# A change to a kernel

A Trainium2 kernel in Tile. Each change is traced through the code before it is run; then its result is given, and at the end why.

## The inputs

From the reference program:

~~~python
D_MODEL = 2048
BATCH = 1
SEQ = 256
DEPTH = 2
N_EVEN = (DEPTH + 1) // 2
N_ODD = DEPTH // 2
RMS_EPS = 1e-6
NEG_BIG = -1e30
MLSTM_WIDTH = D_MODEL // 2
MLSTM_HEADS = 4
MLSTM_DV = MLSTM_WIDTH // MLSTM_HEADS
MLSTM_DK = MLSTM_DV // 2
MLSTM_CHUNK = 64
F_BIAS_INIT = 3.0
RNN_WIDTH = D_MODEL // 2
RNN_BLOCKS = 8
RNN_BLOCK = RNN_WIDTH // RNN_BLOCKS
CONV_WIDTH = 4
CONV_LEFT = 2
RGLRU_C = 8.0
IN_SIZES = (MLSTM_HEADS * MLSTM_DK,
            MLSTM_HEADS * MLSTM_DK,
            MLSTM_WIDTH,
            MLSTM_WIDTH,
            4 * MLSTM_HEADS,
            RNN_WIDTH,
            RNN_WIDTH)
IN_SPLITS = tuple(sum(IN_SIZES[:i + 1]) for i in range(len(IN_SIZES) - 1))
D_IN = sum(IN_SIZES)
ATTN_HEADS = 16
ATTN_DH = D_MODEL // ATTN_HEADS
DILATED_PATTERNS = ((128, 1), (512, 4), (2048, 16))
ATTN_BLOCK = 64
ALIBI_MAX_BIAS = 8.0
D_FF = ((8 * D_MODEL + 3 * 256 - 1) // (3 * 256)) * 256
kernel_name = 'hybrid_mlstm_rglru_dilated_encoder'
def setup_inputs(seed: int = 0) -> dict:
    key = jax.random.key(seed)
    ks = jax.random.split(key, 24)
    f32 = jnp.float32
    nrm = lambda k, shape, scale: scale * jax.random.normal(k, shape, f32)
    gain = lambda k, shape: 1.0 + nrm(k, shape, 0.02)
    gate_offset = jnp.repeat(jnp.array([0.0, F_BIAS_INIT, 0.0, F_BIAS_INIT], f32), MLSTM_HEADS)
    u = jax.random.uniform(ks[10], (N_EVEN, 2, RNN_WIDTH), f32, minval=0.9, maxval=0.999)
    a0 = u ** (1.0 / RGLRU_C)
    lam = jnp.log(a0) - jnp.log1p(-a0)
    return {
        'x': nrm(ks[0], (BATCH, SEQ, D_MODEL), 1.0),
        'e_norm': gain(ks[1], (N_EVEN, D_MODEL)),
        'e_w_in': nrm(ks[2], (N_EVEN, D_MODEL, D_IN), D_MODEL ** -0.5),
        'e_gate_b': gate_offset + nrm(ks[3], (N_EVEN, 4 * MLSTM_HEADS), 0.5),
        'e_conv_w': nrm(ks[4], (N_EVEN, CONV_WIDTH, RNN_WIDTH), 0.5),
        'e_conv_b': nrm(ks[5], (N_EVEN, RNN_WIDTH), 0.02),
        'e_rg_wa': nrm(ks[6], (N_EVEN, 2, RNN_BLOCKS, RNN_BLOCK, RNN_BLOCK), RNN_BLOCK ** -0.5),
        'e_rg_ba': nrm(ks[7], (N_EVEN, 2, RNN_WIDTH), 0.02),
        'e_rg_wx': nrm(ks[8], (N_EVEN, 2, RNN_BLOCKS, RNN_BLOCK, RNN_BLOCK), RNN_BLOCK ** -0.5),
        'e_rg_bx': nrm(ks[9], (N_EVEN, 2, RNN_WIDTH), 0.02),
        'e_rg_lam': lam,
        'e_head_g': gain(ks[11], (N_EVEN, MLSTM_WIDTH)),
        'e_w_out': nrm(ks[12], (N_EVEN, D_MODEL, D_MODEL), D_MODEL ** -0.5),
        'o_norm': gain(ks[13], (N_ODD, D_MODEL)),
        'o_w_qkv': nrm(ks[14], (N_ODD, D_MODEL, 3 * D_MODEL), D_MODEL ** -0.5),
        'o_w_o': nrm(ks[15], (N_ODD, D_MODEL, D_MODEL), D_MODEL ** -0.5),
        'f_norm': gain(ks[16], (DEPTH, D_MODEL)),
        'f_w1': nrm(ks[17], (DEPTH, D_MODEL, D_FF), D_MODEL ** -0.5),
        'f_w3': nrm(ks[18], (DEPTH, D_MODEL, D_FF), D_MODEL ** -0.5),
        'f_w2': nrm(ks[19], (DEPTH, D_FF, D_MODEL), D_FF ** -0.5),
        'final_norm': gain(ks[20], (D_MODEL,)),
    }
def setup_inputs(seed=0):
    import zlib
    import numpy as np
    out = dict(_drawn_inputs(seed))
    spreads = {}
    factors = {'e_rg_ba': 8.0,
     'e_rg_bx': 8.0,
     'e_head_g': 6.744,
     'o_norm': 7.309,
     'f_norm': 3.014,
     'final_norm': 2.882}
    for name, (base, spread) in spreads.items():
        noise = np.random.default_rng([zlib.crc32(name.encode()), seed]).standard_normal(out[name].shape)
        drawn = base * np.exp(spread * noise) if base else spread * noise
        out[name] = __import__('jax').numpy.asarray(drawn.astype(out[name].dtype))
    for name, factor in factors.items():
        out[name] = (out[name] * factor).astype(out[name].dtype)
    return out
~~~

## The kernel

This version passes the check below. Parts that the changes do not touch are left out, as marked.

~~~python
from contextlib import ExitStack
import numpy as np
import concourse.bass as bass
import concourse.tile as tile
from concourse import mybir
from concourse._compat import with_exitstack
F32 = mybir.dt.float32
F32R = mybir.dt.float32r
AF = mybir.ActivationFunctionType
ALU = mybir.AluOpType
PSUM = bass.MemoryType.PSUM
D = 2048
S = 256
P = 128
KB = D // P
CW = 512
NCD = D // CW
MH = 4
DK = 128
DV = 256
RB = 8
AH = 16
DH = 128
UPS = ((0, 3), (3, 6), (6, 9), (9, 11))
SEVEN = (1, 2, 3)
EPS = 1e-6
BIG = 1e30
G_E, G_F0, G_O, G_F1 = 0, 16, 32, 48
C_W, C_B = 64, 96
C_BA, C_BX, C_LAM, C_HG = 104, 120, 136, 152
C_N = 160
RAW_BUFS = 3
SPLIT_BUFS = 4
AHEAD = 3
SLOTS = 8
SLOT = 2112
EV_BUFS = 10
M4_BUFS = 6
CONC = 3
LAG = 1
WARM = 9
RS0 = 9
ORDER = "v0 x0 x1 q0 v1 q1 o0 o1 g0 g1"
class Chunk:
    def __init__(self, evac):
        self.acc = None
        self.ext = None
        self.small = False
        self.at_once = getattr(evac, "at_once", False)
        self.evac = evac
@with_exitstack
def trunk_kernel(ctx: ExitStack, tc: tile.TileContext, a, out):
    nc = tc.nc
    V, A, PE, GP, SP = nc.vector, nc.scalar, nc.tensor, nc.gpsimd, nc.sync
    const = ctx.enter_context(tc.tile_pool(name="const", bufs=1))
    rawp = ctx.enter_context(tc.tile_pool(name="rawp", bufs=RAW_BUFS))
    whp = ctx.enter_context(tc.tile_pool(name="whp", bufs=SPLIT_BUFS))
    wlp = ctx.enter_context(tc.tile_pool(name="wlp", bufs=SPLIT_BUFS))
    evp = ctx.enter_context(tc.tile_pool(name="evp", bufs=EV_BUFS))
    s8p = ctx.enter_context(tc.tile_pool(name="s8p", bufs=SLOTS))
    m4p = ctx.enter_context(tc.tile_pool(name="m4p", bufs=M4_BUFS))
    rbp = ctx.enter_context(tc.tile_pool(name="rbp", bufs=2))
    smp = ctx.enter_context(tc.tile_pool(name="smp", bufs=6))
    accp = ctx.enter_context(tc.tile_pool(name="accp", bufs=4, space=PSUM))
    tpp = ctx.enter_context(tc.tile_pool(name="tpp", bufs=2, space=PSUM))
    mxp = ctx.enter_context(tc.tile_pool(name="mxp", bufs=2, space=PSUM))
    ctx.enter_context(tc.manual_schedule())
    def slot(shape, dt=F32, name="s8"):
        t = s8p.tile([P, SLOT], dt, tag="s8", name=name)
        n = int(np.prod(shape))
        v = t[:, :n]
        if len(shape) == 1:
            return v
        pat = {2: "p (a b) -> p a b", 3: "p (a b c) -> p a b c", 4: "p (a b c d) -> p a b c d"}[len(shape)]
        return v.rearrange(pat, **dict(zip("abcd"[1:], shape[1:])))
    def m4(shape, name="m4", dt=F32):
        t = m4p.tile([P, 1024], dt, tag="m4", name=name)
        n = int(np.prod(shape))
        return t[:, :n].rearrange("p (a b) -> p a b", b=shape[1])
    def ev(name="ev"):
        return evp.tile([P, CW], F32, tag="ev", name=name)
    def tp(name="tp"):
        return tpp.tile([P, 2, 256], F32, tag="tp", name=name)
    def mx(name="mx"):
        return mxp.tile([P, CW], F32, tag="mx", name=name)
    held = {"mx": False}
    def lag():
        for _ in range(LAG):
            yield
    def take():
        while held["mx"]:
            yield
        held["mx"] = True
    def give():
        held["mx"] = False
    def sm(n, name="sm"):
        t = smp.tile([P, 32], F32, tag="sm", name=name)
        return t[:, :n]
    def bcast(ap_dram, n):
        return bass.AP(tensor=ap_dram.tensor, offset=ap_dram.offset, ap=[[0, P], [1, n]])
    gbias = const.tile([P, 16], F32, name="gbias")
    half = const.tile([P, 16], F32, name="half")
    cpk = const.tile([P, 192], F32, name="cpk")[:, :C_N]
    cst = const.tile([P, 3, P], F32, name="cst")
    ehr = const.tile([MH, MH, P], F32R, name="ehr")
    ident, upper, lower = cst[:, 0, :], cst[:, 1, :], cst[:, 2, :]
    ones = const.tile([P, P], F32, name="ones")
    xT = const.tile([P, KB, 2, S], F32R, name="xT")
    hgh = const.tile([P, 16], F32, name="hgh")[:, :RB]
    def transpose(o, i, n=P):
        PE.transpose(o, i, ident[:n, :n])
    def power(dst, src, n):
        GP.tensor_tensor(dst, src, half[:, :n], op=ALU.pow)
    items = []
    steps = []
    x_in = {}
    def load_xT(k0, n):
        i, r = divmod(k0, 8)
        if i not in x_in:
            x_in[i] = slot((8, S), name="xin")
        SP.dma_start(x_in[i][:, r:r + n, :], a["xT"][:, k0:k0 + n, :])
    def use_xT(kb):
        src = x_in[kb // 8][:, kb % 8, :]
        g = cpk[:, G_E + kb:G_E + kb + 1]
        A.mul(xT[:, kb, 0, :], src, g)
        V.scalar_tensor_tensor(
            xT[:, kb, 1, :], src, g, xT[:, kb, 0, :].bitcast(F32), op0=ALU.mult, op1=ALU.subtract
        )
    def wload(src, n):
        def load(t):
            if n < 4:
                m = 2 if n else 1
                for k in range(0, 4, m):
                    load_xT(4 * n + k, m)
                    SP.dma_start(t[:, k:k + m, :], src[:, k:k + m, :])
                return
            SP.dma_start(t, src)
        return load
    loaded = {}
    pos = {"load": 0, "split": 0}
    def emit_load():
        i = pos["load"]
        if i < len(items):
            t = rawp.tile([P, 4, CW], F32, tag="raw", name="raw")
            items[i](t)
            loaded[i] = t
            pos["load"] += 1
    splits = {}
    sums = {}
    def weight_sums(it):
        w = loaded[it]
        b11, b12, b21, b22 = (w[:, i::2, 256 * j:256 * j + 256] for i in range(2) for j in range(2))
        t1, t2, t4 = ts = [ev("ws").rearrange("p (a b) -> p a b", a=2) for _ in range(3)]
        V.tensor_tensor(t1, b12, b11, op=ALU.subtract)
        V.tensor_tensor(b12, b22, b12, op=ALU.subtract)
        V.tensor_tensor(t2, b22, t1, op=ALU.subtract)
        V.tensor_tensor(t4, b21, t2, op=ALU.subtract)
        sums[it] = []
        for t in ts:
            f = m4((4, 256), "wf", F32R).rearrange("p (i a) b -> p i a b", i=2)
            A.copy(f[:, 0], t)
            V.tensor_tensor(f[:, 1], t, f[:, 0].bitcast(F32), op=ALU.subtract)
            sums[it].append(f)
    def emit_split(s):
        st = steps[s]
        it = st["item"]
        if st["seven"] and st["half"] == 0:
            weight_sums(it)
        raw = loaded[it][:, 2 * st["half"]:2 * st["half"] + 2, :]
        hi = whp.tile([P, 2, CW], F32R, tag="wh", name="wh")
        lo = wlp.tile([P, 2, CW], F32R, tag="wl", name="wl")
        for k in (0, 1) if s < 2 else (slice(0, 2),):
            if s < 2:
                use_xT(2 * s + k)
            elif s < KB // 2:
                use_xT(2 * s)
                use_xT(2 * s + 1)
            A.copy(hi[:, k], raw[:, k])
            V.tensor_tensor(lo[:, k], raw[:, k], hi[:, k].bitcast(F32), op=ALU.subtract)
        splits[s] = (hi, lo)
        if st["seven"]:
            splits[s] = (hi, lo, [t[:, :, st["half"]] for t in sums[it]])
            if st["last_half"]:
                sums.pop(it)
        if st["last_half"]:
            loaded.pop(it)
            emit_load()
    def add_unit(src, ch, kb0, first, last, act, seven=None):
        items.append(wload(src, len(items)))
        it = len(items) - 1
        for h in range(2):
            steps.append({
                "item": it, "half": h, "last_half": h == 1, "ch": ch, "kb": kb0 + 2 * h, "act": act,
                "first": first and h == 0, "last": last and h == 1, "wide": False, "before": None, "seven": seven,
            })
    def add_chunk(src, n_kg, act, evac, kgs=None):
        ch = Chunk(evac)
        for j, kg in enumerate(kgs or range(n_kg)):
            add_unit(src[kg], ch, 4 * kg, j == 0, j == n_kg - 1, act)
        return ch
    def add_blocks(units):
        for i in range(0, len(units), 2):
            pair = []
            for src, act, evac in units[i:i + 2]:
                items.append(wload(src, len(items)))
                pair.append((len(items) - 1, Chunk(evac), act))
            for h in range(2):
                for it, ch, act in pair:
                    steps.append({
                        "item": it, "half": h, "last_half": h == 1, "ch": ch, "kb": 8 * h, "act": act,
                        "first": h == 0, "last": h == 1, "wide": True, "before": None, "seven": None,
                    })
    urgent, queue, active = [], [], []
    def advance(lst):
        for g in list(lst):
            try:
                next(g)
            except StopIteration:
                lst.remove(g)
    def run_tasks():
        advance(urgent)
        while queue and len(active) < CONC:
            active.append(queue.pop(0))
        advance(active)
    flags = set()
    def until(flag):
        n = 0
        while flag not in flags:
            run_tasks()
            n += 1
            assert n < 10000, flag
    def narrow(st, hi, lo, toks):
        for j in range(2):
            x2 = st["act"](st["kb"] + j)
            f, e = st["first"] and j == 0, st["last"] and j == 1
            for t in toks:
                xh, xl = (x2[:, i, t * P:(t + 1) * P] for i in range(2))
                acc = st["ch"].acc[t]
                PE.matmul(acc, xh, hi[:, j, :], start=f, stop=False)
                PE.matmul(acc, xh, lo[:, j, :], start=False, stop=False)
                PE.matmul(acc, xl, hi[:, j, :], start=False, stop=e)
    def seven_products(st, hi, lo, ts):
        ch = st["ch"]
        a1, a2 = (st["act"](st["kb"] + j) for j in range(2))
        sf = st["seven"](st["kb"])
        if ch.ext is None:
            ch.ext = [accp.tile([P, CW], F32, tag="acc", name="ext") for _ in range(2)]
            ch.opened = set()
        (c0, c1), (e0, e1) = ch.acc, ch.ext
        def a(x, t):
            return x[:, 0, t * P:(t + 1) * P], x[:, 1, t * P:(t + 1) * P]
        def sa(k):
            return sf[:, k, 0, :], sf[:, k, 1, :]
        def b(j, n):
            return hi[:, j, n * 256:n * 256 + 256], lo[:, j, n * 256:n * 256 + 256]
        def tb(k):
            return ts[k][:, 0, :], ts[k][:, 1, :]
        todo = [
            (a(a1, 0), b(0, 0), e0, 0), (sa(0), tb(0), e0, 1), (sa(1), tb(1), e1, 0), (sa(2), b(0, 1), e1, 1),
            (a(a2, 0), b(1, 0), c0, 0), (sa(3), b(1, 1), c0, 1), (a(a2, 1), tb(2), c1, 0),
        ]
        for (xh, xl), (wh, wl), dst, n in ([todo[k] for k in (1, 0, 3, 2, 5, 4, 6)] if st["last"] else todo):
            o = dst[:, n * 256:n * 256 + 256]
            new = dst is not c0 and dst is not c1 and id(dst) not in ch.opened
            ch.opened.add(id(dst))
            end = st["last"] and n == 0
            PE.matmul(o, xh, wh, start=new, stop=False)
            PE.matmul(o, xh, wl, start=False, stop=False)
            PE.matmul(o, xl, wh, start=False, stop=end)
    def emit_step(s):
        st = steps[s]
        if st["before"]:
            st["before"]()
        for f in range(s, min(s + AHEAD + 1, len(steps))):
            if f not in splits and f >= pos["split"]:
                emit_split(f)
                pos["split"] = f + 1
        ch = st["ch"]
        hi, lo, *ts = splits.pop(s)
        if ch.acc is None:
            if ch.small:
                ch.acc = [mx("acc") for _ in range(2)]
            else:
                ch.acc = [accp.tile([P, CW], F32, tag="acc", name="acc") for _ in range(1 if st["wide"] else 2)]
        if st["wide"]:
            acc = ch.acc[0]
            wh, wl = (w.rearrange("p a (b f) -> p (a b) f", f=P) for w in (hi, lo))
            for j in range(8):
                x2 = st["act"](st["kb"] + j)
                f, e = st["first"] and j == 0, st["last"] and j == 7
                PE.matmul(acc, wh[:, j, :], x2.rearrange("p a b -> p (a b)"), start=f, stop=False)
                PE.matmul(acc[:, :S], wl[:, j, :], x2[:, 0, :], start=False, stop=e)
        elif st["seven"]:
            seven_products(st, hi, lo, *ts)
        else:
            narrow(st, hi, lo, (0, 1))
        run_tasks()
        if st["last"]:
            g = ch.evac(ch)
            if ch.at_once:
                next(g, None)
            urgent.append(g)
    def act_x(kb):
        return xT[:, kb]
    cur = {}
    def split2(dst, src):
        A.copy(dst[:, 0, :], src)
        V.tensor_tensor(dst[:, 1, :], src, dst[:, 0, :].bitcast(F32), op=ALU.subtract)
    def join(acc, dst):
        A.copy(dst, acc[:, S:])
        V.tensor_tensor(dst, acc[:, :S], dst, op=ALU.add)
    def rstd_rows(r):
        dg = ev("dg")
# ... lines 314 to 318 left out
        ps = mx("rbp")
        for t in range(2):
            PE.matmul(ps[:, t * P:(t + 1) * P], ones, dg[:, t * P:(t + 1) * P], start=True, stop=True)
        yield
        rb = rbp.tile([P, S], F32, tag="rb", name="rb")
# ... lines 324 to 326 left out
    def norm_evac(n, gains, ssq, xt, last=False):
        def gen(ch):
# ... lines 329 to 332 left out
            for t in range(2):
                j = ev("sqj")
                A.activation(j, xs[t], AF.Square, accum_out=ssq[:, t, n:n + 1])
            ch.acc = None
            if last:
                yield
                for t in range(2):
                    V.tensor_tensor(xs[t], xs[t], cur["fg"][:, n * CW:(n + 1) * CW], op=ALU.mult)
                if n == NCD - 2:
                    cur["part"] = const.tile([P, 2], F32, name="ssq_part")
                    V.tensor_reduce(cur["part"], ssq[:, :, :NCD - 1], axis=mybir.AxisListType.X, op=ALU.add)
                    V.tensor_scalar(cur["part"], cur["part"], D * EPS, None, op0=ALU.add)
                return
            yield
            for p in range(2):
                if p and n < NCD - 1:
                    yield
                ps = tp("nT")
                for k in range(2):
                    f0 = (2 * p + k) * P
                    for t in range(2):
                        transpose(ps[:, k, t * P:(t + 1) * P], xs[t][:, f0:f0 + P])
                for k in range(2):
                    kb = 4 * n + 2 * p + k
                    g = cpk[:, gains + kb:gains + kb + 1]
                    A.mul(xT[:, kb, 0, :], ps[:, k, :], g)
                    V.scalar_tensor_tensor(
                        xT[:, kb, 1, :], ps[:, k, :], g, xT[:, kb, 0, :].bitcast(F32),
                        op0=ALU.mult, op1=ALU.subtract,
                    )
            flags.add(f"xT{gains}_{n}")
            if n == NCD - 1:
                r = const.tile([P, 2], F32, name=f"rstd{gains}")
# ... lines 366 to 372 left out
                flags.add(f"rstd{gains}")
        gen.at_once = n == NCD - 1
        return gen
    def act_norm(gains):
        def act(kb):
            until(f"xT{gains}_{kb // 4}")
            return act_x(kb)
        return act
    rg = {}
    def rg_block(b):
        def gen(ch):
            if b == 0:
                rg["xc"] = slot((RB, S), name="xc")
            xc = rg["xc"][:, b, :]
            e = ev("xr")
            xp = e[:, :260]
            V.memset(e[:, 0:2], 0.0)
            V.memset(e[:, 258:260], 0.0)
            while "rstd_e" not in flags:
                yield
            join(ch.acc[0], e[:, 2:258])
            ch.acc = None
            V.tensor_tensor(e[:, 2:258], e[:, 2:258], cur["rB"], op=ALU.mult)
            yield
            w = cpk[:, C_W + 4 * b:C_W + 4 * b + 4]
            A.activation(
                xc, xp[:, 2:258], AF.Identity, bias=cpk[:, C_B + b:C_B + b + 1], scale=w[:, 2:3],
            )
            for j in (0, 1, 3):
                V.scalar_tensor_tensor(xc, xp[:, j:j + S], w[:, j:j + 1], xc, op0=ALU.mult, op1=ALU.add)
            if b == RB - 1:
                queue.append(rg_scans())
            yield
        return gen
    def rg_scans():
        while "gates" not in flags:
            yield
        rg["h"] = slot((RB, S), name="rgh")
        wts = [rg_weights(0)]
        for c in range(RB // 2):
            if c + 1 < RB // 2:
                wts.append(rg_weights(c + 1))
            yield from rg_scan(c, wts.pop(0))
    def rg_weights(c):
        wt = m4((8, P), name="rgw")
        GP.dma_start(wt, a["rgw"][c])
        return wt.rearrange("p (k d b) f -> p k d b f", k=2, d=2)
    def rg_scan(c, wt):
        xc = rg["xc"][:, 2 * c:2 * c + 2, :]
        s1, s2 = slot((2, 2, 2, S), name="rg1"), slot((2, 2, 2, S), name="rg2")
        ta, tt = s1[:, 0], s1[:, 1]
        tx, te = s2[:, 0], s2[:, 1]
        for b in range(2):
            for d in range(2):
                q = 8 * d + 2 * c + b
                ps = tp("rgp").rearrange("p a b -> p (a b)")
                for k in range(2):
                    PE.matmul(ps[:, k * S:(k + 1) * S], wt[:, k, d, b, :], xc[:, b, :], start=True, stop=True)
                th = ev("tha")
                A.activation(th[:, :S], ps[:, :S], AF.Tanh, scale=0.5, bias=rg["hb"][:, q:q + 1])
# ... lines 433 to 441 left out
        A.activation(tt, tt, AF.Sqrt, scale=0.25)
# ... lines 443 to 457 left out
    def gr_block(b):
        def gen(ch):
# ... lines 460 to 472 left out
            b0 = b - 3
            while not {f"rgh{b0 // 2}", f"rgh{b0 // 2 + 1}"} <= flags:
                yield
            yt = ys["y", 8 + b0] = slot((4, 2, S), F32R, name="yb")
            V.tensor_tensor(t, t, rg["h"][:, b0:b0 + 4, :], op=ALU.mult)
            yield
# ... lines 479 to 486 left out
    def gates_task():
        rg["hb"] = const.tile([P, 32], F32, name="hb")
        V.tensor_scalar(rg["hb"], cpk[:, C_BA:C_BA + 32], 0.5, None, op0=ALU.mult)
        wg = cur.pop("wg")
        wgs = slot((KB, P), F32R, name="wgs")
        GP.memset(wgs.bitcast(F32), 0.0)
        while pos["split"] < 9:
# ... lines 494 to 499 left out
        ps = mx("gp")
        for kb in range(KB):
            PE.matmul(ps, wgs[:, kb, :], act_x(kb).rearrange("p a b -> p (a b)"), start=kb == 0, stop=kb == KB - 1)
        yield
        e = ev("grow")
# ... lines 505 to 519 left out
        give()
        while "rstd_e" not in flags:
            yield
        g = const.tile([P, 2, 16], F32, name="gates")
        for t in range(2):
            V.scalar_tensor_tensor(g[:, t, :], gs[:, t, :], cur["rstd"][:, t:t + 1], gbias, op0=ALU.mult, op1=ALU.add)
        z = const.tile([P, 32], F32, name="lsz")
        V.tensor_copy(z[:, :16].rearrange("p (t j) -> p t j", t=2), g[:, :, 8:16])
        V.tensor_copy(z[:, 16:], cpk[:, C_LAM:C_LAM + 16])
        az = const.tile([P, 32], F32, name="lsa")
        V.scalar_tensor_tensor(az, z, -1.0, z, op0=ALU.mult, op1=ALU.max)
        A.activation(az, az, AF.Exp, scale=-1.0)
        A.activation(az, az, AF.Ln, bias=ones[:, 0:1])
        V.scalar_tensor_tensor(az, z, 0.0, az, op0=ALU.min, op1=ALU.subtract)
        rg["hc"] = const.tile([P, 16], F32, name="hc")
        rg["nhc"] = const.tile([P, 16], F32, name="nhc")
# ... lines 536 to 543 left out
        F = fp[:, :16].rearrange("p (t j) -> p t j", t=2)
# ... lines 545 to 552 left out
        Fs = const.tile([P, 2, 8], F32, name="Fs")
        V.tensor_copy(Fs, F)
        give()
        nB = const.tile([P, 2, 8], F32, name="nB")
# ... lines 557 to 588 left out
        em = const.tile([P, 2, 8], F32, name="em")
# ... lines 590 to 630 left out
    def ml_head(h):
# ... lines 632 to 638 left out
        ps = mx("qkp")
# ... lines 640 to 654 left out
        def args(o, n, d, t0, s):
            V.tensor_scalar(
                w[:, o:o + n], mb[:, d, t0:t0 + n], nB[:, s, 4 * d + h:4 * d + h + 1], 0.0,
                op0=ALU.subtract, op1=ALU.min,
            )
# ... lines 660 to 671 left out
        if h == 0:
            ml["ss"] = const.tile([P, 2, MH], F32, name="mss")
# ... lines 674 to 702 left out
    def ml_out(c):
# ... lines 704 to 713 left out
        for t in range(2):
            y = ev("ya")
            for k in range(2):
# ... lines 717 to 720 left out
                )
            es.append(y)
        yield
        yield from lag()
        for p in range(2):
            ps = tp("yT")
            for k in range(2):
                for t in range(2):
# ... lines 729 to 739 left out
    def o_chunk(c):
        def gen(ch):
            if c == 0:
                ml["go"] = slot((2, 1024), name="go")
                ml["ro"] = const.tile([P, 2], F32, name="ro")
                V.tensor_scalar(ml["ro"], cur["rstd"], 0.5, None, op0=ALU.mult)
# ... lines 746 to 754 left out
    def act_y(kb):
        until(f"y{kb}")
        return ys["y", kb // 4 * 4][:, kb % 4]
    xt = []
    def load_x():
        for i in range(2):
            t = slot((2, 1024), name="xres")
            GP.dma_start(t, a["x"][:, :, i * 1024:(i + 1) * 1024])
            xt.append(t)
    at = {}
    def att_qk(i, h):
        def gen(ch):
            e = ev("aqk")
            t = e[:, :S]
            while f"rstd{G_O}" not in flags:
                yield
            if i == 0:
# ... lines 772 to 776 left out
            ch.acc = None
            V.scalar_tensor_tensor(t, t, 1.0 if i else -(DH ** -0.5), cur["rB"], op0=ALU.mult, op1=ALU.mult)
            split2(at["qk", h][:, 2 * i:2 * i + 2, :], t)
            if i == 1:
                queue.append(att_head(h))
            yield
        return gen
    def att_v(g):
        def gen(ch):
            t_v = slot((2, 2, CW), F32R, "av")
            while f"rstd{G_O}" not in flags:
                yield
            for t in range(2):
# ... lines 790 to 798 left out
    def mm3(o, lhs, rhs, start, stop):
        PE.matmul(o, lhs[0], rhs[0], start=start, stop=False)
        PE.matmul(o, lhs[0], rhs[1], start=False, stop=False)
        PE.matmul(o, lhs[1], rhs[0], start=False, stop=stop)
    def att_head(h):
        qk, v, ab = at.pop(("qk", h)), at["v", h // 4], at.pop(("bias", h))
        if h % 4 == 0:
            at["o", h // 4] = slot((4, 2, S), F32R, name="oT")
        yield
        yield from lag()
        yield from take()
        ps = mx("asc")
# ... lines 811 to 815 left out
        st = sm(6, "ast")
# ... lines 817 to 832 left out
        yield from lag()
        pt = tp("apT")
        for k in range(2):
            for t in range(2):
# ... lines 837 to 852 left out
    def act_o(kb):
        until(f"ao{kb}")
        return at["o", kb // 4][:, kb % 4]
    def ffn(l, gains, nxt):
        st = {}
        act = act_norm(gains)
        def up1(c):
            def gen(ch):
                while f"rstd{gains}" not in flags:
                    yield
                es = [ev("up") for t in range(2)]
                if ch.ext:
                    (c0, c1), (e0, e1) = ch.acc, ch.ext
                    l_, r_ = slice(0, 256), slice(256, CW)
                    x0, x1 = es
# ... lines 868 to 873 left out
                    V.tensor_tensor(x0, c0, x0, op=ALU.add)
                    V.tensor_tensor(x1, c1, x1, op=ALU.add)
                for t in range(2):
                    A.activation(es[t], es[t] if ch.ext else ch.acc[t], AF.Silu, scale=cur["rstd"][:, t:t + 1])
                ch.acc = ch.ext = None
                st["e", c] = es
                flags.add(f"up{l}_{c}")
                yield
            return gen
        def up3(c):
            def gen(ch):
                while f"up{l}_{c}" not in flags:
                    yield
                es = st.pop(("e", c))
                for t in range(2):
                    V.scalar_tensor_tensor(
                        es[t], ch.acc[t], cur["rstd"][:, t:t + 1], es[t], op0=ALU.mult, op1=ALU.mult
                    )
                ch.acc = None
                yield
                yield from lag()
                h = st["h", c] = slot((4, 2, S), F32R, name="hT")
                for p in range(2):
                    ps = tp("hTp")
                    for k in range(2):
                        f0 = (2 * p + k) * P
                        for t in range(2):
                            transpose(ps[:, k, t * P:(t + 1) * P], es[t][:, f0:f0 + P])
                    A.copy(h[:, 2 * p:2 * p + 2, 0, :], ps)
                    V.tensor_tensor(
                        h[:, 2 * p:2 * p + 2, 1, :], ps, h[:, 2 * p:2 * p + 2, 0, :].bitcast(F32), op=ALU.subtract
                    )
                    for k in range(2):
                        flags.add(f"h{l}_{4 * c + 2 * p + k}")
                    yield
            return gen
        def act_h(kb):
            until(f"h{l}_{kb}")
            return st["h", kb // 4][:, kb % 4]
        sf = {}
        def act_sums():
            for g in SEVEN:
                while f"xT{gains}_{g}" not in flags:
                    yield
                two = slot((2, 4, 2, P), F32R, "sf")
                for j, kb in enumerate((4 * g, 4 * g + 2)):
                    f = two[:, j]
                    v = ev("sa")
                    x = xT[:, kb:kb + 2].bitcast(F32)
                    vv = v.rearrange("p (j t) -> p j t", j=2)
                    V.tensor_tensor(vv, x[:, :, 0, :], x[:, :, 1, :], op=ALU.add)
                    a11, a21, a12, a22 = (vv[:, j, t * P:(t + 1) * P] for j in range(2) for t in range(2))
                    w = ev("sb").rearrange("p (k t) -> p k t", k=4)
                    V.tensor_tensor(w[:, 0], a21, a22, op=ALU.add)
                    V.tensor_tensor(w[:, 2], a11, a21, op=ALU.subtract)
                    V.tensor_tensor(w[:, 1], w[:, 0], a11, op=ALU.subtract)
                    V.tensor_tensor(w[:, 3], a12, w[:, 1], op=ALU.subtract)
                    A.copy(f[:, :, 0, :], w)
                    V.tensor_tensor(f[:, :, 1, :], w, f[:, :, 0, :].bitcast(F32), op=ALU.subtract)
                    sf[kb] = f
                    flags.add(f"sf{l}_{kb}")
                    yield
        def seven(kb):
            until(f"sf{l}_{kb}")
            return sf[kb]
        at_first = len(steps)
        for hidx, (c0, c1) in enumerate(UPS):
            for c in range(c0, c1):
                chs = Chunk(up1(c)), Chunk(up3(c))
                chs[1].small = True
                for g in range(4):
                    add_unit(a["w1"][l, c][g], chs[0], 4 * g, g == 0, g == 3, act,
                             seven if c and g in SEVEN else None)
                    add_unit(a["w3"][l, c][g], chs[1], 4 * g, g == 0, g == 3, act)
            last = hidx == len(UPS) - 1
            if last:
                ssq = const.tile([P, 2, NCD], F32, name=f"ssq{l}")
            chs = []
            for n in range(NCD):
                if not last:
                    def evac(ch, n=n):
                        c_ = (n % 2) * CW
                        for t in range(2):
                            dst = xt[n // 2][:, t, c_:c_ + CW]
                            V.tensor_tensor(dst, ch.acc[t], dst, op=ALU.add)
                        ch.acc = None
                        yield
                else:
                    evac = norm_evac(n, nxt, ssq, xt, last=nxt < 0)
                chs.append(Chunk(evac))
            for n, kgs in ((0, range(c0, c1 - 1)), (1, range(c0, c1 - 1)), (0, (c1 - 1,)), (1, (c1 - 1,)),
                           (2, range(c0, c1)), (3, range(c0, c1))):
                for kg in kgs:
                    add_unit(a["w2"][l, n][kg], chs[n], 4 * kg, kg == c0, kg == c1 - 1, act_h)
        steps[at_first]["before"] = lambda: queue.append(act_sums())
        return ssq
    V.memset(ones, 1.0)
    A.dma_start(cpk, a["cpk"])
    A.copy(half[:, :2], ones[:, :2])
    GP.memset(half, -0.5)
    warm = mx("warm")
    for _ in range(WARM):
        PE.matmul(warm[:, :P], ones, ones, start=True, stop=True)
    def more_consts():
        while pos["split"] < 24:
            yield
        V.tensor_scalar(hgh, cpk[:, C_HG:C_HG + RB], 0.5, None, op0=ALU.mult)
        A.copy(ehr.rearrange("p a b -> p (a b)"), cur.pop("ehot"))
    def first_rstd():
        sums = ev("xss")[:, :S]
        while pos["split"] < RS0:
            yield
        for i in range(2):
            x = x_in.pop(i)
            A.square(x, x)
            yield
            for h in (4, 2):
                V.tensor_tensor(x[:, :h, :], x[:, :h, :], x[:, h:2 * h, :], op=ALU.add)
            if i == 0:
                V.tensor_tensor(sums, x[:, 0, :], x[:, 1, :], op=ALU.add)
            else:
                for h in range(2):
                    V.tensor_tensor(sums, sums, x[:, h, :], op=ALU.add)
# ... lines 997 to 999 left out
        ps = mx("xss")
        for t in range(2):
            PE.matmul(ps[:, t:t + 1], sums[:, t * P:(t + 1) * P], ones[:, 0:1], start=True, stop=True)
        yield
        r = const.tile([P, 2], F32, name="rstd_e")
# ... lines 1005 to 1011 left out
        flags.add("rstd_e")
    def part(p):
        n = int(p[-1]) if p[-1].isdigit() else 0
        if p[0] == "v":
            add_chunk(a["w_v"][n], 4, act_x, v_chunk(n))
        elif p[0] == "o":
            add_chunk(a["w_og"][n], 4, act_x, o_chunk(n))
        elif p[0] == "x":
            add_blocks([(a["w_xr"][b], act_x, rg_block(b)) for b in range(4 * n, 4 * n + 4)])
        elif p[0] == "q":
            add_blocks([(a["w_qk"][4 * i + h], act_x, qk_block(i, h)) for h in (2 * n, 2 * n + 1) for i in range(2)])
        elif p[0] == "g":
            add_blocks([(a["w_gr"][b], act_x, gr_block(b)) for b in range(4 * n, 4 * n + 4)])
    for p in ORDER.split():
        part(p)
    def out_proj(w, gains, act, name, order):
        ssq = const.tile([P, 2, NCD], F32, name=name)
        chs = [Chunk(norm_evac(n, gains, ssq, xt)) for n in range(NCD)]
        flat = [kg for kgs in order for kg in kgs]
        for kgs in order:
            for n in range(2):
                for kg in kgs:
                    add_unit(w[n, kg], chs[n], 4 * kg, kg == flat[0], kg == flat[-1], act)
        for n in range(2, NCD):
            for kg in range(4):
                add_unit(w[n, kg], chs[n], 4 * kg, kg == 0, kg == 3, act)
    first = len(steps)
    out_proj(a["w_out"], G_F0, act_y, "ssq_o0", ((0, 2), (3,), (1,)))
    steps[first + 8]["before"] = load_x
    ffn(0, G_F0, G_O)
    act = act_norm(G_O)
    for g in range(4):
        add_chunk(a["w_av"][g], 4, act, att_v(g))
        add_blocks([(a["w_aqk"][16 * i + 4 * g + h], act, att_qk(i, 4 * g + h)) for h in range(4) for i in range(2)])
    out_proj(a["w_o"], G_F1, act_o, "ssq_o1", ((0, 1, 2), (3,)))
    ssq = ffn(1, G_F1, -1)
    def load_fg():
        cur["fg"] = slot((D,), name="fg")
        GP.dma_start(cur["fg"], bcast(a["final_norm"], D))
    steps[-16]["before"] = load_fg
    for _ in range(RAW_BUFS):
        emit_load()
    wg = cur["wg"] = m4((KB, 16), "wg")
    SP.dma_start(wg, a["wg"])
    SP.dma_start(cst, a["cst"])
    SP.dma_start(gbias, bcast(a["gate_b"], 16))
    ehot = cur["ehot"] = ev("ehot")[:MH, :]
    SP.dma_start(ehot, a["ehot"].rearrange("p a b -> p (a b)"))
    urgent.append(more_consts())
    urgent.append(first_rstd())
    queue.append(gates_task())
    tail = AHEAD + 1
    for s in range(len(steps) - tail):
        emit_step(s)
    while urgent or active or queue:
        run_tasks()
    for s in range(pos["split"], len(steps)):
        emit_split(s)
    n = NCD - 1
    ch = steps[-1]["ch"]
    ends = [splits.pop(s) for s in range(len(steps) - tail, len(steps))]
    if ch.acc is None:
        ch.acc = [accp.tile([P, CW], F32, tag="acc", name="acc") for _ in range(2)]
    r = const.tile([P, 2], F32, name="rstd_f")
    for t in range(2):
        for st, (hi, lo) in zip(steps[-tail:], ends):
            narrow(st, hi, lo, (t,))
        xs = xt[n // 2][:, t, CW:]
        V.tensor_tensor(xs, ch.acc[t], xs, op=ALU.add)
# ... lines 1081 to 1083 left out
        rt = r[:, t:t + 1]
        V.tensor_scalar(rt, ssq[:, t, n:n + 1], cur["part"][:, t:t + 1], 1.0 / D, op0=ALU.add, op1=ALU.mult)
        power(rt, rt, 1)
        rows = slice(t * P, (t + 1) * P)
        V.tensor_scalar(xt[0][:, t, :], xt[0][:, t, :], rt, None, op0=ALU.mult)
        SP.dma_start(out[rows, :2 * CW], xt[0][:, t, :])
        A.mul(xt[1][:, t, :CW], xt[1][:, t, :CW], rt)
        A.dma_start(out[rows, 2 * CW:3 * CW], xt[1][:, t, :CW])
        V.tensor_scalar(o, o, rt, None, op0=ALU.mult)
        SP.dma_start(out[rows, 3 * CW:], o)
def tiled(w):
    k, n = w.shape
    return np.ascontiguousarray(w.reshape(k // 512, 4, P, n // CW, CW).transpose(3, 0, 2, 1, 4))
def blocks(w):
    n = w.shape[1]
    return np.ascontiguousarray(w.reshape(KB, P, n // P, P).transpose(2, 1, 0, 3)).reshape(n // P, P, 4, CW)
def per_partition(v):
    return v.reshape(-1, P).T
def constants():
    i = np.arange(P)
    cst = np.stack([i[:, None] == i, i[:, None] <= i, i[:, None] >= i], 1).astype(np.float32)
    ehot = np.zeros((MH, MH, P), np.float32)
    for h in range(MH):
        ehot[h, h] = 1.0
    d = np.abs(i[:, None] + P - np.arange(384))
    n = (d <= 64).astype(int) + (d % 4 == 0) + (d % 16 == 0)
    slopes = np.exp2(np.float32(-8.0) * np.arange(1, AH + 1, dtype=np.float32) / np.float32(AH))
    pen = slopes[:, None, None] * d.astype(np.float32)
    ab = np.where(n > 0, pen - np.log(np.maximum(n, 1)).astype(np.float32), np.float32(BIG))
    return cst, ehot, np.ascontiguousarray(ab.transpose(1, 0, 2).astype(np.float32))
def arrange(x, e_norm, e_w_in, e_gate_b, e_conv_w, e_conv_b, e_rg_wa, e_rg_ba, e_rg_wx, e_rg_bx,
# ... lines 1115 to 1119 left out
    cst, ehot, ab = constants()
    cpk = np.concatenate(
        [per_partition(e_norm[0]), per_partition(f_norm[0]), per_partition(o_norm[0]), per_partition(f_norm[1]),
         e_conv_w[0].reshape(4, RB, P).transpose(2, 1, 0).reshape(P, 32), per_partition(e_conv_b[0]),
# ... lines 1124 to 1126 left out
    return {
        "xT": c(x[0].T.reshape(KB, P, S).transpose(1, 0, 2)),
        "x": c(x[0].reshape(2, P, D).transpose(1, 0, 2)),
        "w_v": tiled(v), "w_xr": blocks(xr), "w_qk": blocks(np.concatenate([q, k], axis=1)),
        "w_og": tiled(o), "w_gr": blocks(gr),
        "wg": c(g[:, perm].reshape(KB, P, 16).transpose(1, 0, 2)),
        "gate_b": c(e_gate_b[0][perm]),
        "cpk": c(cpk), "cst": cst, "ehot": ehot, "abias": ab,
        "rgw": c(rgw.transpose(2, 4, 0, 1, 3, 5)).reshape(RB // 2, P, 8, P),
        "w_out": tiled(e_w_out[0]),
# ... lines 1137 to 1143 left out
def kernel(**inputs):
# ... lines 1145 to 1149 left out
    for name, v in arrays.items():
        maps[f"in_{name}"] = v
        aps[name] = nc.dram_tensor(f"in_{name}", v.shape, mybir.dt.from_np(v.dtype), kind="ExternalInput").ap()
    out = nc.dram_tensor("out_0", (S, D), F32, kind="ExternalOutput").ap()
# ... lines 1154 to 1158 left out
~~~

## The check

Each version is built for the chip and then run in the instruction-level simulator with its race detector on. The run must end, and the outputs must be finite and agree with the reference within bounds. A version can fail by a data race, a semaphore race, a deadlock, NaN or inf, wrong values, a read of memory that it has not written, or a refusal by the build. The simulator fills memory that was never written with NaN and refuses most reads of bytes that still belong to an earlier tile. Tile gives a tile its slot at its first write; tiles of one tag take their slots in the order in which the code first writes them, while other ready work may be reordered; a deadlock over slots is found when the kernel is built.

## Change 1, to the kernel above

~~~diff
--- before.py
+++ after.py
@@ -264,8 +264,11 @@
             new = dst is not c0 and dst is not c1 and id(dst) not in ch.opened
             ch.opened.add(id(dst))
             end = st["last"] and n == 0
-            PE.matmul(o, xh, wh, start=new, stop=False)
-            PE.matmul(o, xh, wl, start=False, stop=False)
+            if not new and len(wl.shape) == 2 and dst is c1:
+                PE.matmul(o[:, None, :].to_broadcast([P, 2, 256]), xh, ts[2], start=False, stop=False)
+            else:
+                PE.matmul(o, xh, wh, start=new, stop=False)
+                PE.matmul(o, xh, wl, start=False, stop=False)
             PE.matmul(o, xl, wh, start=False, stop=end)
     def emit_step(s):
         st = steps[s]
~~~

### Trace

1. The diff has one hunk, in `seven_products`. When `not new and len(wl.shape) == 2 and dst is c1`, the matmuls `xh*wh` and `xh*wl` become one. Its moving operand is `ts[2]` and its output is `o[:, None, :].to_broadcast([P, 2, 256])`, with `start=False, stop=False`. The third matmul, `xl*wh`, stays. It touches the PSUM tile `c1` (tag `acc`, or `mx` for a small chunk), and no pool, tag or semaphore is added.

2. Which entries take the branch? `todo` has seven entries, and only `(a(a2, 1), tb(2), c1, 0)` names `c1`. `c1` is unpacked from `ch.acc` and the same object sits in the tuple, so `is` holds. `new` requires `dst is not c1`, hence it is False. `wl` is `ts[2][:, 1, :]`, shape [128, 256], so its length is 2. The branch is taken once per seven step, including the reordered list of the last step, where index 6 stays last.

3. Is `ts[2]` the right data and shape? `f` is `m4((4, 256), "wf", F32R)` rearranged to [128, 2, 2, 256] with `i` for high and low. `splits[s]` stores `t[:, :, st["half"]]`, giving [128, 2, 256] with outer step 512 elements. `hi, lo, *ts = splits.pop(s)` followed by `*ts` passes the list of three. `ts[2][:, 0]` equals `wh` and `ts[2][:, 1]` equals `wl`. The values are written in `weight_sums` by `A.copy(f[:, 0], t)` and the following subtraction, both before use, and Tile tracks the read of both.

4. Limits of the moving operand: 2*256 = 512 columns, the maximum that the Trainium skill's tensor-engine page gives. Both operands are F32R as before: `xh` is `a2[:, 0, 128:256]`, [128, 128]. The contraction is over 128 partitions.

5. Is `c1` opened before a `start=False` write? `seven if c and g in SEVEN` leaves group g = 0 narrow. Its first step runs `narrow` with `f` True for j = 0 and sets the bits for all 512 columns of both banks. Seven steps g = 1, 2, 3 then accumulate. The trip c = 0 has no seven steps, a middle trip c = 5 has six, and the last c = 10 has six. Missing bits are excluded by `f, e = st["first"] and j == 0, ...`.

6. What does the output pattern name? `o` is `c1[:, 0:256]`, 1024 bytes per partition. The added dimension has step 0 and count 2, so columns 0..255 are named twice by one instruction. It stays in one bank and on partitions 0..127. No bounds problem arises.

7. Do both passes add? The intended result is c1 + xh*wh + xh*wl. The PSUM page of the Trainium skill says a matmul without `first_mm` adds where the bit is set, element by element, but does not say what one matmul does when its output names an element twice. If each of the 512 results is applied in stream order, both land, 256 columns apart. If the old sum is gathered for the whole output and the sums are then stored, the second pass replaces the first and xh*wh is lost.

8. Size of such a loss: xh*wh is the main part of a2(token half 1) times the t4 weight sum, while xh*wl is only the rounding residue. The loss would recur for six steps of each c from 1 to 10, in both layers. `up1` reads `c1` with `V.tensor_tensor(x1, c1, x1, op=ALU.add)`, so `x1` would be wrong at full scale but finite.

9. Ordering: the matmul precedes `xl*wh` into the same columns on the same engine, and the tensor-engine page says matmuls complete in program order. Readers on VectorE come at evacuation, after `stop=end`, and the bank dependency covers them. Both old instructions are replaced by one, so no wait is dropped. Part of `up1` is left out, but the printed additions from `c1` suffice.

10. Elsewhere in the passing code a high and low pair in one matmul goes to separate columns: `PE.matmul(acc, wh[:, j, :], x2.rearrange("p a b -> p (a b)"), ...)` writes 512 distinct columns and `join` adds them on other engines. So that path gives no evidence that a repeated destination accumulates.

11. Weighing: shapes, data, opened bits and ordering all hold. The deciding access is the step-0 output, for which no page promises two additions. The leading fault is the loss of the high product, giving finite wrong values; a refusal of the pattern is less likely, and a pass remains quite possible.

Verdict before the run: it gives wrong values (chance of passing: 42 in 100).

### Result

The version was refused by the build.

~~~text
AssertionError: Matmult output 0 (acc_3508): the access pattern [[512, 128], [0, 2], [1, 256]] ([step, count] pairs, steps in elements) names some elements more than once. No semaphore wait can go between two writes of one instruction, and bass does not define which of them stays (an accumulating DMA loses additions). Name each element once, or split the instruction into several, each waiting for the one before to complete.
  line 1158, in kernel: trunk_kernel(tc, aps, out)
  line 1068, in trunk_kernel: emit_step(s)
  line 297, in emit_step: seven_products(st, hi, lo, *ts)
  line 268, in seven_products: PE.matmul(o[:, None, :].to_broadcast([P, 2, 256]), xh, ts[2], start=False, stop=False)
~~~

## Trying a fix

Step 6 found it: `[0, 2]` in the message's pattern names each of 256 columns of `acc_3508` twice. The repair needs 512 distinct columns: `c1` itself serves, once its narrow sums are saved in `rbp`, since all eight PSUM banks are taken; `up1` then adds both halves.

~~~diff
--- before.py
+++ after.py
@@ -47,4 +47,5 @@
         self.ext = None
         self.small = False
+        self.cut = False
         self.at_once = getattr(evac, "at_once", False)
         self.evac = evac
@@ -234,4 +235,5 @@
             x2 = st["act"](st["kb"] + j)
             f, e = st["first"] and j == 0, st["last"] and j == 1
+            cut = st["ch"].cut and st["last_half"] and j == 1
             for t in toks:
                 xh, xl = (x2[:, i, t * P:(t + 1) * P] for i in range(2))
@@ -239,5 +241,5 @@
                 PE.matmul(acc, xh, hi[:, j, :], start=f, stop=False)
                 PE.matmul(acc, xh, lo[:, j, :], start=False, stop=False)
-                PE.matmul(acc, xl, hi[:, j, :], start=False, stop=e)
+                PE.matmul(acc, xl, hi[:, j, :], start=False, stop=e or (cut and t == 1))
     def seven_products(st, hi, lo, ts):
         ch = st["ch"]
@@ -247,4 +249,7 @@
             ch.ext = [accp.tile([P, CW], F32, tag="acc", name="ext") for _ in range(2)]
             ch.opened = set()
+            ch.base = [rbp.tile([P, S], F32, tag="rb", name="base") for _ in range(2)]
+            for n in range(2):
+                V.tensor_copy(ch.base[n], ch.acc[1][:, n * 256:n * 256 + 256])
         (c0, c1), (e0, e1) = ch.acc, ch.ext
         def a(x, t):
@@ -262,9 +267,9 @@
         for (xh, xl), (wh, wl), dst, n in ([todo[k] for k in (1, 0, 3, 2, 5, 4, 6)] if st["last"] else todo):
             o = dst[:, n * 256:n * 256 + 256]
-            new = dst is not c0 and dst is not c1 and id(dst) not in ch.opened
+            new = dst is not c0 and id(dst) not in ch.opened
             ch.opened.add(id(dst))
             end = st["last"] and n == 0
-            if not new and len(wl.shape) == 2 and dst is c1:
-                PE.matmul(o[:, None, :].to_broadcast([P, 2, 256]), xh, ts[2], start=False, stop=False)
+            if dst is c1:
+                PE.matmul(dst.rearrange("p (a b) -> p a b", a=2), xh, ts[2], start=new, stop=False)
             else:
                 PE.matmul(o, xh, wh, start=new, stop=False)
@@ -876,5 +881,9 @@
                     V.tensor_tensor(x0[:, r_], x0[:, r_], u2, op=ALU.add)
                     V.tensor_tensor(x0, c0, x0, op=ALU.add)
-                    V.tensor_tensor(x1, c1, x1, op=ALU.add)
+                    V.tensor_tensor(x1[:, l_], c1[:, l_], x1[:, l_], op=ALU.add)
+                    V.tensor_tensor(x1[:, l_], c1[:, r_], x1[:, l_], op=ALU.add)
+                    V.tensor_tensor(x1[:, l_], x1[:, l_], ch.base[0], op=ALU.add)
+                    V.tensor_tensor(x1[:, r_], x1[:, r_], ch.base[1], op=ALU.add)
+                    ch.base = None
                 for t in range(2):
                     A.activation(es[t], es[t] if ch.ext else ch.acc[t], AF.Silu, scale=cur["rstd"][:, t:t + 1])
@@ -945,4 +954,5 @@
                 chs = Chunk(up1(c)), Chunk(up3(c))
                 chs[1].small = True
+                chs[0].cut = c > 0
                 for g in range(4):
                     add_unit(a["w1"][l, c][g], chs[0], 4 * g, g == 0, g == 3, act,
~~~

The merged output now names 512 columns once each. On the first seven step `start=new` opens a fresh group over all of `c1`, after VectorE has saved its two halves, so no narrow sum is lost. The new risk lies in `rbp`: its two slots must be free of the row scales by then, which the printed order suggests. The left-out lines of `up1` likely do not read `c1`. Both risks look small. Chance of passing: 80 in 100.

The patched version passed the check.

The run confirms that 512 distinct columns are accepted and that the values agree; it was not run on a chip. The patch cures the fault and keeps the merged matmul. It adds a wait: the merged matmul of a chunk's first seven step waits for two copies on VectorE. One `ev` tile could hold both saved halves, untried. The `cut` lines were not tested alone; the forecast guessed at left-out `up1` lines.

## Why change 1 failed

The deciding rule comes from the message: one instruction may name an output element only once, since no semaphore wait can go between two writes of one instruction and which of them stays is not defined. The Trainium skill's DMA page gives a like rule for a DMA destination. Before the change, each of the separate matmuls wrote the plain slice `o`, so each named its columns once.

On a chip. The build refuses this version, so no program exists and nothing reaches a chip.

The trace in hindsight. Step 6 found the fact that decides the case, "columns 0..255 are named twice by one instruction", but tested it only against the bank, the partitions and the bounds. Step 7 then assumed that the instruction would be built, and asked whether both passes add. Step 11 set refusal aside as "less likely" with no line to support that ranking.

What would have shown the result is the written operand itself: a step of 0 with a count above 1. The check counts a refusal by the build as a failure, and that comes before any value. The wrong values of step 8 were never computed, since the build stopped first.

Step 10 came close to the cure: its 512 distinct columns, added on other engines, are the form that the patched version takes within `c1`.

Step 1 has a smaller slip: it allows `c1` to carry the tag `mx`. `chs[1].small = True` marks only the `up3` chunk, and `seven` is passed only for `chs[0]`, so `c1` in a seven step always comes from `accp` with tag `acc`.

To carry over. When a change gives a matmul a new output pattern, write out the [step, count] pairs of the written operand and look for an element named more than once, as by a step of 0 with a count above 1 or by rows longer than the step between them. This builder refuses such a matmul output, so settle that before reasoning about the sums.
